# Placement of the softmax and angle work buffer in the hand-laid SBUF map of the encoder kernel

A Trainium2 kernel in raw Bass, reviewed for correctness before it was run.

## The reference

~~~python
import math
import jax, jax.numpy as jnp
from jax import lax
import numpy as np
D_MODEL = 2048
BATCH = 1
SEQ = 256
DEPTH = 1
N_MEM = 256
MEM_HEADS = 4
MEM_HD = 256
BRANCH_WIDTH = 1024
MEM_WIDTH = MEM_HEADS * MEM_HD
HG_HEADS = 8
HG_DK = 128
HG_DV = 128
HG_WIDTH = HG_HEADS * HG_DK
HG_CHUNK = 64
MLA_HEADS = 8
MLA_Q_RANK = 512
MLA_KV_RANK = 512
MLA_NOPE = 128
MLA_ROPE = 64
MLA_V = 128
MLA_QK = MLA_NOPE + MLA_ROPE
MLA_WIDTH = MLA_HEADS * MLA_V
ROPE_THETA = 10000.0
Q_BLOCK = 128
N_BRANCH = 3
D_FF = -(-8 * D_MODEL // (3 * 256)) * 256
ALPHA = (2.0 * DEPTH) ** 0.25
BETA = (8.0 * DEPTH) ** -0.25
LN_EPS = 1e-5
RMS_EPS = 1e-6
IN_SPLITS = (HG_WIDTH, HG_WIDTH, HG_WIDTH, HG_WIDTH, HG_WIDTH,
             MLA_Q_RANK, MLA_KV_RANK, MLA_ROPE, MEM_WIDTH, N_BRANCH * D_MODEL)
IN_WIDTH = sum(IN_SPLITS)
kernel_name = "hybrid_hgrn2_mla_memory_deepnorm_encoder"
def _split(a, sizes):
    idx, acc = [], 0
    for s in sizes[:-1]:
        acc += s
        idx.append(acc)
    return jnp.split(a, idx, axis=-1)
def _layernorm(x, g, b):
    xf = x.astype(jnp.float32)
    mu = jnp.mean(xf, -1, keepdims=True)
    xc = xf - mu
    var = jnp.mean(xc * xc, -1, keepdims=True)
    return (xc * lax.rsqrt(var + LN_EPS) * g.astype(jnp.float32) + b.astype(jnp.float32)).astype(x.dtype)
def _rmsnorm(x, g):
    xf = x.astype(jnp.float32)
    ms = jnp.mean(xf * xf, -1, keepdims=True)
    return (xf * lax.rsqrt(ms + RMS_EPS) * g.astype(jnp.float32)).astype(x.dtype)
def _rope(x, cos, sin):
    xf = x.astype(jnp.float32)
    x1, x2 = jnp.split(xf, 2, axis=-1)
    return jnp.concatenate([x1 * cos - x2 * sin, x2 * cos + x1 * sin], -1).astype(x.dtype)
def _chunk_gla(q, k, v, log_f):
    Z, B, H, T, dk = q.shape
    dv = v.shape[-1]
    n = T // HG_CHUNK
    def to_chunks(a):
        a = a.reshape(Z, B, H, n, HG_CHUNK, a.shape[-1])
        return jnp.moveaxis(a, 3, 0)
    tri = jnp.tril(jnp.ones((HG_CHUNK, HG_CHUNK), dtype=bool))[:, :, None]
    def step(S, inp):
        qc, kc, vc, gc = inp
        b = jnp.cumsum(gc, axis=-2)
        inter = jnp.einsum('zbhtk,zbhkv->zbhtv', qc * jnp.exp(b), S)
        diff = b[..., :, None, :] - b[..., None, :, :]
        decay = jnp.exp(jnp.where(tri, diff, -jnp.inf))
        att = jnp.einsum('zbhtk,zbhsk,zbhtsk->zbhts', qc, kc, decay)
        intra = jnp.einsum('zbhts,zbhsv->zbhtv', att, vc)
        b_last = b[..., -1:, :]
        S = jnp.swapaxes(jnp.exp(b_last), -1, -2) * S + jnp.einsum(
            'zbhsk,zbhsv->zbhkv', kc * jnp.exp(b_last - b), vc)
        return S, inter + intra
    S0 = jnp.zeros((Z, B, H, dk, dv), jnp.float32)
    _, o = lax.scan(step, S0, (to_chunks(q), to_chunks(k), to_chunks(v), to_chunks(log_f)))
    o = jnp.moveaxis(o, 0, 3)
    return o.reshape(Z, B, H, T, dv)
def _hgrn2_branch(q_raw, i_raw, f_fw_raw, f_bw_raw, g_raw, lb, norm_g):
    B, S, _ = q_raw.shape
    f32 = jnp.float32
    def heads(a):
        a = a.reshape(a.shape[:-1] + (HG_HEADS, -1))
        return jnp.swapaxes(a, -2, -3)
    q = heads(jax.nn.silu(q_raw.astype(f32)))
    v = heads(i_raw.astype(f32))
    f_raw = jnp.stack([f_fw_raw, f_bw_raw]).astype(f32)
    lbz = lb[:, None, None, :]
    f = lbz + (1.0 - lbz) * jax.nn.sigmoid(f_raw)
    k = heads(1.0 - f)
    log_f = heads(jnp.log(f))
    flip = lambda a: jnp.flip(a, axis=-2)
    qz = jnp.stack([q, flip(q)])
    vz = jnp.stack([v, flip(v)])
    kz = jnp.stack([k[0], flip(k[1])])
    gz = jnp.stack([log_f[0], flip(log_f[1])])
    o = _chunk_gla(qz, kz, vz, gz)
    o = o[0] + flip(o[1])
    o = _rmsnorm(jnp.swapaxes(o, 1, 2), norm_g)
    o = o.reshape(B, S, HG_WIDTH) * jax.nn.sigmoid(g_raw.astype(f32))
    return o.astype(q_raw.dtype)
def _mla_branch(cq_raw, ckv_raw, krope_raw, cos, sin, g_cq, g_ckv, w_uq, w_ukv):
    B, S, _ = cq_raw.shape
    q = (_rmsnorm(cq_raw, g_cq) @ w_uq).reshape(B, S, MLA_HEADS, MLA_QK)
    q = jnp.concatenate([q[..., :MLA_NOPE],
                         _rope(q[..., MLA_NOPE:], cos[:, :, None, :], sin[:, :, None, :])], -1)
    kv = (_rmsnorm(ckv_raw, g_ckv) @ w_ukv).reshape(B, S, MLA_HEADS, MLA_NOPE + MLA_V)
    k_rope = _rope(krope_raw, cos, sin)
    k = jnp.concatenate([kv[..., :MLA_NOPE],
                         jnp.broadcast_to(k_rope[:, :, None, :], (B, S, MLA_HEADS, MLA_ROPE))], -1)
    v = kv[..., MLA_NOPE:]
    scale = MLA_QK ** -0.5
    qb = jnp.moveaxis(q.reshape(B, S // Q_BLOCK, Q_BLOCK, MLA_HEADS, MLA_QK), 1, 0)
    def attend(qblk):
        s = jnp.einsum('bqhd,bkhd->bhqk', qblk, k).astype(jnp.float32) * scale
        p = jax.nn.softmax(s, axis=-1).astype(v.dtype)
        return jnp.einsum('bhqk,bkhd->bqhd', p, v)
    o = lax.map(attend, qb)
    return jnp.moveaxis(o, 0, 1).reshape(B, S, MLA_WIDTH)
def _memory_branch(q_raw, mem, w_kv):
    B, S, _ = q_raw.shape
    M = mem.shape[1]
    q = q_raw.reshape(B, S, MEM_HEADS, MEM_HD)
    kv = (mem @ w_kv).reshape(B, M, 2, MEM_HEADS, MEM_HD)
    k, v = kv[:, :, 0], kv[:, :, 1]
    s = jnp.einsum('bqhd,bmhd->bhqm', q, k).astype(jnp.float32) * (MEM_HD ** -0.5)
    p = jax.nn.softmax(s, axis=-1).astype(v.dtype)
    return jnp.einsum('bhqm,bmhd->bqhd', p, v).reshape(B, S, MEM_WIDTH)
def setup_inputs(seed: int = 0) -> dict:
    key = jax.random.key(seed)
    ks = jax.random.split(key, 24)
    f32 = jnp.float32
    L = DEPTH
    def nrm(k, shape, scale):
        return jax.random.normal(k, shape, f32) * scale
    def gain(k, shape):
        return 1.0 + 0.02 * jax.random.normal(k, shape, f32)
    return {
        "x": nrm(ks[0], (BATCH, SEQ, D_MODEL), 1.0),
        "mem": nrm(ks[1], (BATCH, N_MEM, D_MODEL), 1.0),
        "positions": jnp.tile(jnp.arange(SEQ, dtype=jnp.int32)[None, :], (BATCH, 1)),
        "ln_emb_g": gain(ks[2], (D_MODEL,)),
        "ln_emb_b": nrm(ks[3], (D_MODEL,), 0.02),
        "hgrn_lb_logits": nrm(ks[4], (2, DEPTH + 1, HG_WIDTH), 0.5),
        "w_in": nrm(ks[5], (L, D_MODEL, IN_WIDTH), D_MODEL ** -0.5),
        "hgrn_norm_g": gain(ks[6], (L, HG_DV)),
        "mla_g_cq": gain(ks[7], (L, MLA_Q_RANK)),
        "mla_g_ckv": gain(ks[8], (L, MLA_KV_RANK)),
        "mla_w_uq": nrm(ks[9], (L, MLA_Q_RANK, MLA_HEADS * MLA_QK), MLA_Q_RANK ** -0.5),
        "mla_w_ukv": nrm(ks[10], (L, MLA_KV_RANK, MLA_HEADS * (MLA_NOPE + MLA_V)), MLA_KV_RANK ** -0.5),
        "mem_w_kv": nrm(ks[11], (L, D_MODEL, 2 * MEM_WIDTH), D_MODEL ** -0.5),
        "w_branch": nrm(ks[12], (L, N_BRANCH, BRANCH_WIDTH, D_MODEL), BETA * BRANCH_WIDTH ** -0.5),
        "w_o": nrm(ks[13], (L, D_MODEL, D_MODEL), BETA * D_MODEL ** -0.5),
        "ln1_g": gain(ks[14], (L, D_MODEL)),
        "ln1_b": nrm(ks[15], (L, D_MODEL), 0.02),
        "w_ffn_gate": nrm(ks[16], (L, D_MODEL, D_FF), D_MODEL ** -0.5),
        "w_ffn_up": nrm(ks[17], (L, D_MODEL, D_FF), D_MODEL ** -0.5),
        "w_ffn_down": nrm(ks[18], (L, D_FF, D_MODEL), BETA * D_FF ** -0.5),
        "ln2_g": gain(ks[19], (L, D_MODEL)),
        "ln2_b": nrm(ks[20], (L, D_MODEL), 0.02),
    }
def reference(x, mem, positions, ln_emb_g, ln_emb_b, hgrn_lb_logits, w_in, hgrn_norm_g,
              mla_g_cq, mla_g_ckv, mla_w_uq, mla_w_ukv, mem_w_kv, w_branch, w_o,
              ln1_g, ln1_b, w_ffn_gate, w_ffn_up, w_ffn_down, ln2_g, ln2_b):
    B, S, D = x.shape
    f32 = jnp.float32
    half = MLA_ROPE // 2
    inv_freq = jnp.power(ROPE_THETA, -jnp.arange(half, dtype=f32) / half)
    ang = positions.astype(f32)[..., None] * inv_freq
    cos, sin = jnp.cos(ang), jnp.sin(ang)
    lb_all = jnp.cumsum(jax.nn.softmax(hgrn_lb_logits.astype(f32), axis=1), axis=1)
    h = _layernorm(x, ln_emb_g, ln_emb_b)
    for l in range(DEPTH):
        proj = h @ w_in[l]
        (q_hg, i_hg, f_fw, f_bw, g_hg, c_q, c_kv, k_rope, q_mem, gates) = _split(proj, IN_SPLITS)
        y_hg = _hgrn2_branch(q_hg, i_hg, f_fw, f_bw, g_hg, lb_all[:, l], hgrn_norm_g[l])
        y_mla = _mla_branch(c_q, c_kv, k_rope, cos, sin, mla_g_cq[l], mla_g_ckv[l],
                            mla_w_uq[l], mla_w_ukv[l])
        y_mem = _memory_branch(q_mem, mem, mem_w_kv[l])
        gsig = jax.nn.sigmoid(gates.astype(f32)).astype(h.dtype).reshape(B, S, N_BRANCH, D)
        merged = (gsig[:, :, 0] * (y_hg @ w_branch[l, 0])
                  + gsig[:, :, 1] * (y_mla @ w_branch[l, 1])
                  + gsig[:, :, 2] * (y_mem @ w_branch[l, 2]))
        mix = merged @ w_o[l]
        h = _layernorm(ALPHA * h + mix, ln1_g[l], ln1_b[l])
        ff = (jax.nn.silu(h @ w_ffn_gate[l]) * (h @ w_ffn_up[l])) @ w_ffn_down[l]
        h = _layernorm(ALPHA * h + ff, ln2_g[l], ln2_b[l])
    return h
_drawn_inputs = setup_inputs
def setup_inputs(seed=0):
    import zlib
    import numpy as np
    out = dict(_drawn_inputs(seed))
    spreads = {}
    factors = {'mem': 3.369,
     'ln_emb_b': 2.709,
     'hgrn_lb_logits': 8.0,
     'hgrn_norm_g': 177.424,
     'mla_g_cq': 8.0,
     'mla_g_ckv': 8.0,
     'mla_w_uq': 3.732,
     'mla_w_ukv': 3.011,
     'mem_w_kv': 3.171,
     'ln1_g': 2.673,
     'ln2_g': 24.731,
     'ln2_b': 24.382,
     'ln1_b': 6.073}
    for name, (base, spread) in spreads.items():
        noise = np.random.default_rng([zlib.crc32(name.encode()), seed]).standard_normal(out[name].shape)
        drawn = base * np.exp(spread * noise) if base else spread * noise
        out[name] = __import__('jax').numpy.asarray(drawn.astype(out[name].dtype))
    for name, factor in factors.items():
        out[name] = (out[name] * factor).astype(out[name].dtype)
    return out
~~~

## The kernel before

This version passed the check below.

Parts that the change does not touch are left out, as marked.

~~~python
from contextlib import ExitStack
import numpy as np
import concourse.bass as bass
from concourse import mybir
F32 = mybir.dt.float32
F32R = mybir.dt.float32r
I32 = mybir.dt.int32
ALU = mybir.AluOpType
ACT = mybir.ActivationFunctionType
P = 128
D = 2048
T = 256
TT = T // P
KD = D // P
BW = 1024
NB = BW // P
RANK = 512
KR = RANK // P
HEADS = 8
NOPE, ROPE, VD = 128, 64, 128
HALF = ROPE // 2
MEM_HEADS, MEM_HD = 4, 256
DFF = 5632
KF = DFF // P
PIECE = 2048
FF_COLUMNS = DFF // 512
SQ = 32
QUADS = P // SQ
ALPHA = 2.0 ** 0.25
LN_EPS, RMS_EPS = 1e-5, 1e-6
MLA_SCALE = float(NOPE + ROPE) ** -0.5
MEM_SCALE = float(MEM_HD) ** -0.5
ROPE_THETA = 10000.0
LEVELS = 8
PI_A, PI_B = 6.28125, 0.0019350051879882812
PI_C = 2 * np.pi - PI_A - PI_B
ROUND = 12582912.0
PHASES = [("mem_k", 8), ("mem_v", 8), ("c_q", 4), ("c_kv", 4), ("f_fw", 8), ("f_bw", 8), ("q_hg", 8), ("i_hg", 8),
          ("uq_nope", 2), ("uq_rope", 1), ("uk", 2), ("uv", 2), ("k_rope", 1), ("q_mem", 8), ("g_hg", 8),
          ("gates", 48), ("branch", 24), ("w_o", 16), ("ffn", 88), ("down", 44)]
FIRST = {}
PIECES = 0
for _name, _count in PHASES:
    FIRST[_name] = PIECES
    PIECES += _count
GROUPS = {"mem_k": 4, "mem_v": 2, "q_mem": 4, "g_hg": 4, "f_fw": 4, "f_bw": 4, "q_hg": 4, "i_hg": 2, "c_q": 1, "c_kv": 1,
          "uq_nope": 4, "uq_rope": 2, "uk": 4, "uv": 2, "k_rope": 1, "gates": 12, "branch": 12, "w_o": 4, "ffn": 22,
          "down": 4}
GROUP = {}
_g = 0
for _name, _count in PHASES:
    GROUP[_name] = _g
    _g += GROUPS[_name]
TWO_BY_256 = ("c_q", "c_kv", "gates", "branch", "ffn")
SPLIT = ("mem_k", "f_fw", "f_bw", "q_hg", "q_mem", "g_hg")
LOW = {}
for _name in SPLIT:
    for _k in range(GROUPS[_name]):
        LOW[GROUP[_name] + _k] = len(LOW)
U_KM, U_VM, U_QM, U_G, U_GATES = 0, 4, 8, 12, 16
LOOK = 2
FF_SLOT = 5
EARLY = 3
HALF_PIECE = PIECE // 2
EARLY_PARTS = [(n, HALF_PIECE * h) for n in range(EARLY) for h in range(2)]
MEM_PARTS = [slice(4 * c, 4 * c + 4) for c in range(4)]
EXTRA = 4
UNITS = U_GATES + 24
STATS_SLOT, NORM_SLOT = 6, 8
CONST_SLOT = 16
LN_SLOT = 11
HG_SLOT, HG_STEPS, PAIRS = FIRST["i_hg"] + 1, 13, 4
HG_END = HG_SLOT + HG_STEPS * PAIRS + 3
ATTN_SLOTS = [FIRST["q_mem"] + 4 + 4 * u for u in range(HEADS)] + [HG_END + 10 + 3 * u for u in range(MEM_HEADS)]
assert ATTN_SLOTS[-1] + 4 < FIRST["branch"]
UNITS_ATTN = len(ATTN_SLOTS)
class Nth:
    def __init__(self, c, i=None, step=0):
        self.c, self.i, self.step = c, i, step
    def __add__(self, k):
        return Nth(self.c + k, self.i, self.step)
    def at(self, m):
        assert self.step % m == 0
        return self.c % m
    def over(self, m):
        assert self.step % m == 0
        return self.c // m if self.i is None else self.i * (self.step // m) + self.c // m
    def value(self):
        return self.over(1)
def hg_count(pair, step):
    return 11 * pair + (step if step < 10 else 10)
def encoder_program(nc, stream, mem_t, x, pos, ln_rows, lb_logits, hg_gain, c_gains, inv_freq, identity, level_masks,
                    head_mask, out):
    scratch = nc.dram_tensor("scratch", (UNITS, P, 512), F32, kind="Internal").ap()
    h_scratch = nc.dram_tensor("h_scratch", (T, D), F32, kind="Internal").ap()
    turned_scratch = nc.dram_tensor("turned_scratch", (2, TT * QUADS, P, P), F32, kind="Internal").ap()
    merged_scratch = nc.dram_tensor("merged_scratch", (3, TT * QUADS, P, P), F32, kind="Internal").ap()
    ff_scratch = nc.dram_tensor("ff_scratch", (FF_COLUMNS, TT * QUADS, P, P), F32, kind="Internal").ap()
    KB = 1024
    base = -(-nc.sbuf_base // 128) * 128
    def at(name, kb, shape, dt=F32):
        return nc.alloc_sbuf_tensor_at(name, [P] + shape, dt, offset=base + int(kb * KB))
    raw = at("raw", 0, [4, PIECE])
    weight_lo = at("weight_lo", 0, [4, PIECE], F32R)
    weight_hi = at("weight_hi", 32, [4, PIECE], F32R)
    act_both = at("act_both", 64, [2, KD, T], F32R)
    act_hi, act_lo = act_both[:, 0], act_both[:, 1]
    ln2_rows = at("ln2_rows", 64, [2, D])
    extra_raw = at("extra_raw", 120, [4, PIECE])
    extra_lo = at("extra_lo", 120, [4, PIECE], F32R)
    extra_hi = at("extra_hi", 152, [4, PIECE], F32R)
    ident = at("ident", 96, [P])
    masks = at("masks", 96.5, [7, P], I32)
    ones = at("ones", 100, [P])
    cos = at("cos", 100.5, [T])
    sin = at("sin", 101.5, [T])
    prob_t = at("prob_t", 100.5, [2, T])
    small = at("small", 102.5, [256])
    f_fw = at("f_fw", 104, [HEADS, T])
    f_bw = at("f_bw", 112, [HEADS, T])
    q_hg = at("q_hg", 120, [HEADS, T])
    v_hg = at("v_hg", 128, [TT, BW])
    pre_a = at("pre_a", 136, [2, T])
    pre_b = at("pre_b", 138, [2, T])
    pre_c = at("pre_c", 140, [2, T])
    pre_d = at("pre_d", 142, [2, T])
    q_hat = at("q_hat", 144, [2, 2, T])
    k_hat = at("k_hat", 148, [2, 2, T])
    att = at("att", 152, [2, 2, P])
    att_x = at("att_x", 154, [2, 2, P])
    hg_rs = at("hg_rs", 154, [2, T])
    tot_fw = at("tot_fw", 156, [2, T])
    tot_bw = at("tot_bw", 158, [2, T])
    yh_hi = at("yh_hi", 104, [NB, T], F32R)
    yh_lo = at("yh_lo", 112, [NB, T], F32R)
    g_hg = at("g_hg", 128, [HEADS, T])
    q_mem = at("q_mem", 120, [NB, T])
    k_mem = at("k_mem", 128, [NB, T])
    v_mem = at("v_mem", 136, [2, TT, 512])
    q_nope = at("q_nope", 160, [HEADS, T])
    q_rope = at("q_rope", 168, [4, T])
    k_nope = at("k_nope", 172, [HEADS, T])
    c_tok = at("c_tok", 180, [2, TT, RANK])
    k_rope = at("k_rope", 180, [2, T])
    v_mla = at("v_mla", 188, [TT, BW])
    c_hi = at("c_hi", 196, [2 * KR, T], F32R)
    c_lo = at("c_lo", 204, [2 * KR, T], F32R)
    ym_hi = at("ym_hi", 196, [NB, T], F32R)
    ym_lo = at("ym_lo", 204, [NB, T], F32R)
    yc_hi = at("yc_hi", 160, [NB, T], F32R)
    yc_lo = at("yc_lo", 168, [NB, T], F32R)
    spill = at("spill", 212, [4, 512])
    low_a = at("low_a", 144, [2, 2, T])
    low_b = at("low_b", 184, [2, 2, T])
    c_sq = at("c_sq", 136, [RANK])
    rope_x = at("rope_x", 212, [4, T])
    rope_swapped = at("rope_swapped", 216, [4, T])
    prob = at("prob", 220, [2, T])
    mem_raw = at("mem_raw", 164, [KD, T])
    mem_both = at("mem_both", 180, [2, KD, T], F32R)
    mem_hi, mem_lo = mem_both[:, 0], mem_both[:, 1]
    h_tok = at("h_tok", 104, [TT, D])
    ln0_rows = at("ln0_rows", 120, [2, D])
    c_blocks = at("c_blocks", 148, [2, TT * QUADS, P])
    c_land = at("c_land", 156, [2, 4 * T])
    gate = at("gate", 176, [3, TT, 512])
    merged = at("merged", 120, [2, TT, 512])
    product = at("product", 128, [TT, 512])
    merged_blocks = at("merged_blocks", 136, [TT * QUADS, P])
    merged_land = at("merged_land", 140, [2, 4 * T])
    z = at("z", 196, [TT, D])
    ln1_rows = at("ln1_rows", 104, [2, D])
    ff_hi = at("ff_hi", 104, [KF, T], F32R)
    ff_lo = at("ff_lo", 148, [KF, T], F32R)
    ff_land = at("ff_land", 96.5, [4 * T])
    ff_blocks = at("ff_blocks", 192, [TT * QUADS, P])
    silu = at("silu", 212, [TT, 512])
    ff = at("ff", 216, [TT, 512])
    def cols(a, b):
        return small[:, a:b]
    lbl = small[:, 0:32].rearrange("p (d l h) -> p d l h", d=2, l=2)
    lb = small[:, 32:48].rearrange("p (d h) -> p d h", d=2)
    lb_rest = small[:, 48:64].rearrange("p (d h) -> p d h", d=2)
    lb_max = small[:, 64:80].rearrange("p (d h) -> p d h", d=2)
    hgain = cols(80, 81)
    invf = cols(81, 82)
    cgain = cols(84, 84 + 2 * KR)
    rope_sign = cols(92, 93)
    head_rows = cols(93, 95)
    mv = small[:, 96:100].rearrange("p (t k) -> p t k", t=2)
    rstd = cols(100, 102)
    row_max = cols(104, 106)
    row_sum = cols(106, 108)
    spare = cols(108, 109)
    c_ss = small[:, 110:114].rearrange("p (j t) -> p j t", j=2)
    stats = small[:, 128:176].rearrange("p (t c k) -> p t c k", t=2, c=4)
    with ExitStack() as ctx:
        pair = [ctx.enter_context(nc.psum_tensor(f"pair{i}", [P, 2, 512], F32)) for i in range(2)]
        side = [ctx.enter_context(nc.psum_tensor(f"side{i}", [P, 512], F32)) for i in range(4)]
        def sem(name):
            return ctx.enter_context(nc.semaphore(name))
        raw_full = [sem(f"raw_full{i}") for i in range(4)]
        extra_in = [sem(f"extra_in{i}") for i in range(EXTRA)]
        extra_h = sem("extra_h")
        extra_l = sem("extra_l")
        h_ready = sem("h_ready")
        l_ready = sem("l_ready")
        piece_used = sem("piece_used")
        pair_free = [sem(f"pair_free{i}") for i in range(2)]
        act_step = sem("act_step")
        dve_step = sem("dve_step")
        spilled = [sem(f"spilled{i}") for i in range(4)]
        mem_in = [sem(f"mem_in{i}") for i in range(3)]
        early_in = [sem(f"early_in{i}") for i in range(5)]
        early_h = sem("early_h")
        early_l = sem("early_l")
        x_in = [sem(f"x_in{i}") for i in range(2)]
        rows_in = sem("rows_in")
        const_in = sem("const_in")
        ident_in = sem("ident_in")
        ones_set = sem("ones_set")
        mem_h = sem("mem_h")
        mem_l = sem("mem_l")
        var_ready = sem("var_ready")
        root_ready = sem("root_ready")
        h_done = sem("h_done")
        h_saved = sem("h_saved")
        turned = sem("turned")
        turned_h = sem("turned_h")
        turned_l = sem("turned_l")
        low_made = sem("low_made")
        f_open = sem("f_open")
        q_open = sem("q_open")
        f_done = sem("f_done")
        lb_diff = sem("lb_diff")
        lb_exp = sem("lb_exp")
        angle = sem("angle")
        trig = sem("trig")
        c_squared = sem("c_squared")
        c_var = sem("c_var")
        c_root = sem("c_root")
        c_inverse = sem("c_inverse")
        c_scaled = sem("c_scaled")
        c_blocked = sem("c_blocked")
        c_out = sem("c_out")
        c_in = sem("c_in")
        c_hi_done = sem("c_hi_done")
        c_lo_done = sem("c_lo_done")
        q_rotated = sem("q_rotated")
        swapped = sem("swapped")
        rope_turned = sem("rope_turned")
        k_rotated = sem("k_rotated")
        kz_done = sem("kz_done")
        hg_made = sem("hg_made")
        hg_packed_q = sem("hg_packed_q")
        hg_packed_k = sem("hg_packed_k")
        hg_mult = sem("hg_mult")
        hg_taken = sem("hg_taken")
        hg_root = sem("hg_root")
        hg_normed = sem("hg_normed")
        hg_gated = sem("hg_gated")
        yh_h = sem("yh_h")
        yh_l = sem("yh_l")
        g_back = sem("g_back")
        g_open = sem("g_open")
        gates_open = sem("gates_open")
        mem_back = sem("mem_back")
        scored = sem("scored")
        maxed = sem("maxed")
        exped = sem("exped")
        p_done = sem("p_done")
        p_turned = sem("p_turned")
        pt_done = sem("pt_done")
        valued = sem("valued")
        y_h = sem("y_h")
        y_l = sem("y_l")
        gate_full = [sem(f"gate_full{i}") for i in range(3)]
        m_turned = sem("m_turned")
        m_blocked = sem("m_blocked")
        m_out = sem("m_out")
        m_in = sem("m_in")
        ff_made = sem("ff_made")
        ff_turned = sem("ff_turned")
        ff_out = sem("ff_out")
        ff_in = sem("ff_in")
        merged_sum = sem("merged_sum")
        merged_h = sem("merged_h")
        merged_l = sem("merged_l")
        z_in = [sem(f"z_in{i}") for i in range(4)]
        rows1_in = sem("rows1_in")
        rows2_in = sem("rows2_in")
        ff_h = sem("ff_h")
        ff_l = sem("ff_l")
        tile_summed = sem("tile_summed")
        out_rows = sem("out_rows")
        merge_part = sem("merge_part")
        out_done = sem("out_done")
        block = ctx.enter_context(nc.Block())
        def turn_bank(b):
            return side[b % 4][:]
        def extra(n):
            return 0 <= n.c - FIRST["w_o"] - 12 < EXTRA
        def raw_of(n):
            return (extra_raw if extra(n) else raw)[:, n.at(4), :]
        def hi_of(n):
            return (extra_hi if extra(n) else weight_hi)[:, n.at(4), :]
        def lo_of(n):
            return (extra_lo if extra(n) else weight_lo)[:, n.at(4), :]
        def landed(n):
            if extra(n):
                return extra_in[n.at(4)], 16
            return raw_full[n.at(4)], (Nth(n.c // 4, n.i, n.step // 4).value() + (0 if past_extra(n) else 1) - (1 if n.at(4) < EARLY else 0)) * 16
        def past_extra(n):
            return n.c >= FIRST["ffn"]
        def nth_split(n):
            return (n + (1 - EARLY - (EXTRA if past_extra(n) else 0))).value()
        def unit_at(n, later):
            return ATTN_SLOTS.index(n - later) if n - later in ATTN_SLOTS else None
        def wait_taken(eng, g):
            g = g if isinstance(g, Nth) else Nth(g)
            eng.wait_ge(pair_free[g.at(2)], g.over(2) + 1)
        def hg_at(n, later):
            k = n - later - HG_SLOT
            return divmod(k, HG_STEPS) if 0 <= k < HG_STEPS * PAIRS else None
        @block.sync
        def _(sp):
            def phase(name, pattern, **sizes):
                return stream[FIRST[name]:FIRST[name] + dict(PHASES)[name]].rearrange(pattern, **sizes)
            def columns_of_two(n):
                half = 4 * 256
                for name in TWO_BY_256:
                    j = n.c - FIRST[name]
                    if 0 <= j < dict(PHASES)[name]:
                        if name == "gates":
                            c, b, q = j // 12, j // 4 % 3, j % 4
                            src = phase(name, "(c h b f) p e -> c b f p h e", h=2, b=3, f=2)[c, b, q // 2]
                        elif name in ("c_q", "c_kv"):
                            q = j
                            src = phase(name, "(h f) p e -> f p h e", h=2)[q // 2]
                        elif name == "branch":
                            c, b, q = j // 6, j // 2 % 3, j % 2
                            src = phase(name, "(c h b) p e -> c b p h e", h=2, b=3)[c, b]
                        else:
                            c, m, q = j // 8, j // 4 % 2, j % 4
                            src = phase(name, "(c h m f) p e -> m f c p h e", h=2, m=2, f=2)[m, q // 2]
                            src = src[c] if n.i is None else src[bass.ds(n.i, 1)].rearrange("o p h e -> p (o h) e")
                        return src[:, :, q % 2 * half:(q % 2 + 1) * half]
            def load(n):
                if n.c >= 4 and not extra(n):
                    after_extra = n.i is None and 0 <= n.c - FIRST["ffn"] < EXTRA
                    sp.wait_ge(piece_used, (n + (-3 - EXTRA if after_extra else -3)).value())
                part = columns_of_two(n)
                if part is None:
                    src, dst = stream[n.c] if n.i is None else stream[bass.ds(n.value(), 1)]\
                        .rearrange("o p c -> p (o c)"), raw_of(n)
                else:
                    src, dst = part, raw_of(n).rearrange("p (h c) -> p h c", h=2)
                sp.dma_start(dst, src).then_inc(landed(n)[0], 16)
# ... lines 359 to 536 left out
        def _(act):
# ... lines 538 to 606 left out
            def slot(n):
# ... lines 608 to 614 left out
                if n == CONST_SLOT + 1:
                    act.wait_ge(angle, 1)
                    act.activation(cos[:], prob[:, 0, :], ACT.Sin).then_inc(trig, 1)
                    act.activation(sin[:], prob[:, 1, :], ACT.Sin).then_inc(trig, 1)
                if LN_SLOT < n <= LN_SLOT + 4:
                    for b in (2 * (n - 1 - LN_SLOT), 2 * (n - 1 - LN_SLOT) + 1):
# ... lines 621 to 715 left out
            def attention(n):
                u = unit_at(n, 1)
                if u is not None:
# ... lines 719 to 722 left out
                    for t in range(TT):
                        last = act.activation(prob[:, t, :], side[2][:, t * T:(t + 1) * T], ACT.Exp,
                                              bias=row_max[:, t:t + 1], scale=scale,
                                              accum_out=row_sum[:, t:t + 1])
# ... lines 727 to 802 left out
        def _(dve):
# ... lines 804 to 868 left out
            def angles():
                a, turns, r = sin[:], prob[:, 0, :], prob[:, 1, :]
                chain(dve.tensor_copy(a, cos[:].bitcast(I32)))
                chain(dve.tensor_scalar(a, a, invf, None, ALU.mult))
# ... lines 873 to 958 left out
            def attention(n):
# ... lines 960 to 968 left out
                if u is not None:
                    dve.wait_ge(exped, u + 1)
                    chain(dve.reciprocal(row_sum, row_sum))
                    for t in range(TT):
                        last = dve.tensor_scalar(prob[:, t, :], prob[:, t, :], row_sum[:, t:t + 1], None, ALU.mult)
                    last.then_inc(p_done, 1)
            def attention_lo(n):
# ... lines 976 to 1234 left out
        def _(pe):
# ... lines 1236 to 1377 left out
            def attention(n):
                u = unit_at(n, 2)
                if u is not None:
# ... lines 1381 to 1383 left out
                    for k in range(2):
                        for t in range(TT):
                            at_ = k * T + t * P
                            mm = pe.transpose(side[3][:, at_:at_ + P], prob[:, t, k * P:(k + 1) * P], ident[:])
                    mm.then_inc(p_turned, 1)
                u = unit_at(n, 3)
# ... lines 1390 to 1529 left out
def _pieces(inputs):
# ... lines 1531 to 1568 left out
    yield cut(w_in, 0, KD, np.tile(begin["k_rope"] + np.arange(ROPE), 2))
# ... lines 1570 to 1582 left out
def kernel(**inputs):
# ... lines 1584 to 1595 left out
    arrays = {
# ... lines 1597 to 1605 left out
        "inv_freq": np.tile((np.float32(ROPE_THETA) ** (-np.arange(HALF, dtype=np.float32) / np.float32(HALF)))
# ... lines 1607 to 1609 left out
        "head_mask": np.stack([np.tile(np.repeat([-1, 1], HALF), 2), np.repeat([1, 0], ROPE),
# ... lines 1611 to 1613 left out
    args = [nc.dram_tensor(f"in_{name}", a.shape, mybir.dt.from_np(a.dtype), kind="ExternalInput").ap()
            for name, a in arrays.items()]
    out = nc.dram_tensor("out", (T, D), F32, kind="ExternalOutput").ap()
# ... lines 1617 to 1620 left out
~~~

## The change

The change moves `prob`, the 2 KB tile that holds unnormalised and normalised attention probabilities and also serves as scratch for the rotary angles, from 220 KB down to 206 KB. The aim is to free the top of the partition and place `prob` in a region that several short-lived tensors share over time. Shapes, instructions and semaphores stay as they were.

~~~diff
--- before.py
+++ after.py
@@ -154,9 +154,9 @@
     low_b = at("low_b", 184, [2, 2, T])
     c_sq = at("c_sq", 136, [RANK])
     rope_x = at("rope_x", 212, [4, T])
     rope_swapped = at("rope_swapped", 216, [4, T])
-    prob = at("prob", 220, [2, T])
+    prob = at("prob", 206, [2, T])
     mem_raw = at("mem_raw", 164, [KD, T])
     mem_both = at("mem_both", 180, [2, KD, T], F32R)
     mem_hi, mem_lo = mem_both[:, 0], mem_both[:, 1]
     h_tok = at("h_tok", 104, [TT, D])
~~~

## The check

The check is the build for the chip, then a run in the instruction-level simulator with its race detector on. The run must end, and the outputs must be finite and agree with the reference within bounds. The ways it can end:

A. it passes
B. a data race: two accesses to the same memory (SBUF, PSUM or DRAM) that nothing orders, a PSUM bank conflict among them
C. a semaphore race: a wait that different increments can meet, or an increment or clear that is not ordered with a wait and can change what the wait sees
D. deadlock or hang: instructions wait on each other for ever, whether the build finds the cycle, the simulator stops, or the run times out
E. NaN or inf turns up in an output or on the way
F. wrong values: finite, but they differ from the reference by more than the check allows
G. a read of memory that was never written or still holds another tile's data, or an access out of bounds
H. the build refuses the kernel: no space, an operand or instruction that the hardware rules do not allow, or a check of the builder such as low-precision accumulation
I. the chip stops the program with an error

## The review, before the run

Only an address changes, so the question is which tensors occupy 206–208 KB and when. `prob` is `[2, T]` fp32, which is 2·256·4 = 2 KB. Space is not an issue, since the new range lies below the old one, and alignment holds.

**Tensors over 206–208 KB**
- `mem_both` at 180, `[2, KD, T]`, covers 180–212. `mem_lo` is 196–212, so `prob` covers `mem_lo[:, 10]` and `mem_lo[:, 11]`.
- `c_lo` at 204 has 1 KB blocks, so `prob` covers `c_lo[:, 2]` and `c_lo[:, 3]`.
- `ym_lo` at 204, `[NB, T]`, has one 1 KB block per head. `prob` covers heads 2 and 3.
- `z` at 196 covers 196–212, but belongs to the later merge.
- At 220 KB `prob` sat just past `spill` (212–220) and met none of these.

**Angles against the memory projection (least trusted)**
`angles()` uses `turns, r = prob[:, 0, :], prob[:, 1, :]` as DVE scratch. ACT takes the Sin at `n == CONST_SLOT + 1`, slot 17, so DVE fills the scratch around slot 16.

`mem_k` and `mem_v` are pieces 0–15, and PE reads `mem_lo` for them. With two `mem_v` groups of four pieces over 16 k-blocks, piece 14 would read blocks 8–11, which include both covered blocks.

The visible tie between the splitting engines and PE is the raw ring: `sp.wait_ge(piece_used, (n + ... -3).value())`. Landing piece 16 proves 13 pieces used, 0–12. By that wait alone, pieces 13, 14 and 15 may still be pending while DVE writes `turns` and `r`. Draining the group that ends at piece 15 falls in slot 16, on ACT.

No visible wait orders the DVE write after PE's reads of `mem_lo`. The old address needed none. The Trainium skill's architecture overview says engines run in parallel and only semaphores order them, so unless a wait not shown orders the two, this is a write-after-read race. If it came out badly, the memory V values would also be wrong.

**Attention against `ym_lo`**
MLA heads run in slots 68, 72, …, 96. The `ym` tiles take the space of the spent `c_hi`/`c_lo`, while `yc` waits for the `q_nope` region, so `ym` is the MLA output.

Head 2's low half goes to 206–207 KB and head 3's to 207–208 KB. Every later unit executes `act.activation(prob[:, t, :], ...)` over both, including heads 4–7 and the four memory units.

The branch matmul then reads probabilities between 0 and 1 as the low-order remainder of two heads. That error is far above a rounding remainder, so the values are wrong even if every access is ordered.

Head 2's `ym_lo` write by DVE and head 3's Exp by ACT are also close in the schedule. Their order rests on where `attention_lo` falls relative to the `maxed` increment, which is not shown.

**Checked and judged safe**
- `c_lo` is written after `c_q` lands and turns, after the Sin reads. The `uq` pieces 56–58 read its covered blocks before the first Exp at slot 69, which depends on a later PE score.
- `z` should load only after the `ym` reads, and `prob` is finished by then (`ATTN_SLOTS[-1] + 4 < FIRST["branch"]`).
- `prob_t` at 100.5, `rope_x`, `rope_swapped` and `spill` do not touch the new range.
- Semaphore counts, PSUM banks and loop trips are unchanged, so no new hang or semaphore race arises.
- The covered bytes are written before each read, so no uninitialised read is expected. The garbage is finite.
- The builder accepts explicit overlapping allocations, and the kernel uses them throughout.

The change cannot pass on values because `ym_lo` heads 2 and 3 are destroyed. What remains is whether the race detector speaks first. The slot-16 overlap with `mem_lo` happens early, and only an unseen wait on piece 14 or 15 before `angles()` would remove it.

A 2%, B 75%, C 1%, D 1%, E 1%, F 18%, G 1%, H 1%, I 0%.

Forecast: B

## The result

The version read memory that it had not written, or went out of bounds.

~~~text
RuntimeError: Attempt to read data for sbuf tensor ym_lo_94 (id: 51) accessed memory that's potentially conflicting with
  - prob_103 (line 102, 
~~~

## Why

The fault is the new address in `prob = at("prob", 206, [2, T])`. `prob` takes 2 × 256 × 4 bytes, which is 2 KB, so it now covers 206–208 KB of each partition. `ym_lo = at("ym_lo", 204, [NB, T], F32R)` covers 204–212 KB in eight blocks of 1 KB. `prob[:, 0, :]` is therefore exactly `ym_lo` block 2, and `prob[:, 1, :]` is exactly block 3.

Sharing bytes is normal in this map. It is legal when one tensor is finished before the other is written, and here the two lifetimes interleave. Every attention unit writes `prob` through `act.activation(prob[:, t, :], ...)`, and DVE then normalises it in place. There are `HEADS` + `MEM_HEADS` = 12 units. The blocks of `ym_lo` are filled as units finish and must stay intact until the branch product. The assertion `ATTN_SLOTS[-1] + 4 < FIRST["branch"]` places that product after the last unit.

The lines that write and read `ym_lo` are left out, and so is proof of which branch it holds. The conclusion is the same either way:

- If `ym` holds the MLA output, each of the eight heads fills one block. The Exps of later heads then fall on blocks 2 and 3, and so do those of the four memory units. Whether head 3's Exp comes before or after head 2's block is filled rests on lines left out.
- If `ym` holds the memory output, a head of width 256 fills two blocks, so the second memory unit fills blocks 2 and 3. The third and fourth units write `prob` over them.

In both cases the order is: `ym_lo` blocks 2 and 3 written, `prob` written over them, `ym_lo` read. The simulator refuses most reads of bytes that belong to another tensor, and it refused this one. Its message says this: a read for `ym_lo_94` "accessed memory that's potentially conflicting with" `prob_103`. The reader is most probably a branch matmul, but the message as printed does not name the instruction.

No repair is shown. The smallest one is to put back `prob = at("prob", 220, [2, T])`. As a separate repair it is not run, but it yields exactly the earlier version, which passed the check. At 220–222 KB no tensor of the shown map overlaps `prob`: `spill` ends at 220 (212 + 8), `ff` ends at 220 (216 + 4), and `z` and `ym_lo` end at 212. This cures the fault, since the bytes become disjoint.

An added wait could not repair it. `prob` must be rewritten by units that come after blocks 2 and 3 are filled, and those blocks are needed after all the units. With the units in the order the program gives them, no wait keeps both.

Three things are not settled. The new range also covers `mem_lo` blocks 10 and 11, which `angles()` overwrites. The message does not name `mem_lo`, so that overlap may be ordered by lines left out, or it may be a second fault. Which unit's write stood in those bytes is not named in the message as printed. How far the output would have been off was not run.

## On a chip

It would do harm on a chip: the two tensors share physical bytes, so blocks 2 and 3 of `ym_lo` would hold softmax probabilities when they are read, and nothing in the code shown would stop the kernel from ending with wrong values. This rests on the addresses in the code; no chip run is shown.

## The review in hindsight

The review found the cause and chose another letter. It worked out that `prob` lands on blocks 2 and 3 of `ym_lo`, that later units rewrite both, and that "The branch matmul then reads probabilities". That sentence describes a read of bytes that hold another tensor's data, which is case G, yet G got 1%.

The step that went wrong is "The covered bytes are written before each read, so no uninitialised read is expected. The garbage is finite." It asked only whether the bytes had been written, not through which tensor. The simulator follows that owner too, so the read is stopped before any wrong number reaches the comparison. The same holds for the remark that overlapping allocations are accepted: accepting the map at build time says nothing about a read through the displaced name.

The 75% for B rested mainly on the `mem_lo` overlap at the angles, with "No visible wait" as the evidence. The count behind it, piece 16 landing after 13 pieces used, fits `load`. Whether another wait orders the two could not be seen, though. The `ym_lo` conflict needed no such guess, because with the units in program order it fails whatever waits are present, and that made it the firmer basis for a forecast.

## What to carry to other kernels

When a tensor moves in a hand-laid memory map, list every tensor over its new bytes and compare lifetimes, not only addresses. A scratch tile rewritten on every unit must not overlap a part of a result that is filled before the last of those rewrites and read at the end, and no semaphore can mend that while the units keep their order. If the displaced tensor is read without being rewritten through its own name, expect this simulator to stop at that read rather than at the comparison of values.
